# A change to a kernel

A Trainium2 kernel in raw Bass. Each change is traced through the code before it is run; then its result is given, and at the end why.

## The inputs

From the reference program:

~~~python
D_MODEL = 1024
BATCH = 1
SEQ = 1024
DEPTH = 1
CHUNK = 64
WINDOW = 128
WIN_CHUNKS = WINDOW // CHUNK
HEAD_DIM = 64
N_Q_HEADS = 8
N_KV_HEADS = 2
GQA_GROUP = N_Q_HEADS // N_KV_HEADS
ATTN_WIDTH = N_Q_HEADS * HEAD_DIM
KV_WIDTH = N_KV_HEADS * HEAD_DIM
ROPE_THETA = 10000.0
SSM_WIDTH = D_MODEL // 2
SSM_GROUP = 16
SSM_GROUPS = SSM_WIDTH // SSM_GROUP
SSM_STATE = 64
DT_MIN = 0.001
DT_MAX = 0.1
MEM_LEN = 256
X_HEADS = 4
X_HEAD_DIM = 128
X_WIDTH = X_HEADS * X_HEAD_DIM
N_BRANCH = 3
D_FF = 4 * D_MODEL
EPS = 1e-6
NEG_INF = -1e30
_IN_SIZES = [ATTN_WIDTH, KV_WIDTH, KV_WIDTH, SSM_WIDTH, X_WIDTH, N_BRANCH * D_MODEL]
_IN_SPLITS = [int(v) for v in np.cumsum(_IN_SIZES)[:-1]]
IN_COLS = int(sum(_IN_SIZES))
kernel_name = 'chunk_causal_hybrid_swa_s5_memxattn_block'
~~~

The reference program's inputs, by name, type and shape:

~~~text
x: float32 [1, 1024, 1024]
mem: float32 [1, 256, 1024]
positions: int32 [1, 1024]
g_mix_pre: float32 [1, 1024]
g_mix_post: float32 [1, 1024]
g_mem: float32 [1, 1024]
g_mlp_pre: float32 [1, 1024]
g_mlp_post: float32 [1, 1024]
sinks: float32 [1, 8]
w_in: float32 [1, 1024, 4864]
w_mem_kv: float32 [1, 1024, 1024]
ssm_A_re: float32 [1, 32, 64]
ssm_A_im: float32 [1, 32, 64]
ssm_log_dt: float32 [1, 32]
ssm_B_re: float32 [1, 32, 64, 16]
ssm_B_im: float32 [1, 32, 64, 16]
ssm_C_re: float32 [1, 32, 16, 64]
ssm_C_im: float32 [1, 32, 16, 64]
ssm_D: float32 [1, 512]
w_glu: float32 [1, 512, 1024]
w_branch_attn: float32 [1, 512, 1024]
w_branch_ssm: float32 [1, 512, 1024]
w_branch_mem: float32 [1, 512, 1024]
w_out: float32 [1, 1024, 1024]
w_up: float32 [1, 1024, 4096]
w_down: float32 [1, 4096, 1024]
~~~

## The kernel

This version passes the check below. Parts that the changes do not touch are left out, as marked.

~~~python
from contextlib import ExitStack, contextmanager
import numpy as np
import concourse.bass as bass
from concourse import mybir
P = 128
D = 1024
L = 1024
KT = D // P
NT = L // P
MEM = 256
HD = 64
CH = 64
NCH = L // CH
W512 = 512
BT = W512 // P
XH = 4
DFF = 4096
EPS = 1e-6
STEP = 8
NC8 = L // STEP
NPAIR = 16
SG = 16
ST = 64
RP = 4
C_V, C_U, C_QX, C_G = 640, 768, 1280, 1792
UNIT = 2048
# ... lines 27 to 33 stand in the diff
OUT_ORDER = ["w0", "w1", "w2", "h0", "w3", "h1", "w4", "h2", "w5", "h3", "w6", "h4", "w7", "h5", "h6", "h7"]
FIRST = {}
_n = 0
for _name, _count in STAGES:
    FIRST[_name] = _n
# ... lines 39 to 60 left out
def score_event(e):
    return FIRST[f"ssc{e // 8}"] + e % 8
ROPE = [0, 2, 4, 6, 8, 1, 3, 5, 7, 9]
def pv_event(g, part):
# ... lines 65 to 74 stand in the diff
SCALE_AFTER = {5: (0, 1), 8: (2, 3), 12: (4, 5), 13: (6,)}
UP_PRODUCTS = [("uP1", 0, 0), ("uP2", 1, 1), ("uP6", 3, 2), ("uP5", 2, 3), ("uP7", 4, 0), ("uP3", 5, 1), ("uP4", 6, 2)]
DOWN_PRODUCTS = [("dP1", 0, 1, 3), ("dP5", 2, 2, 0), ("dP6", 3, 3, 1), ("dP3", 0, 5, 2), ("dP7", 2, 6, 0), ("dP2", 1, 4, 1), ("dP4", 0, 7, 2)]
# ... lines 78 to 83 left out
def out_event(kind, t, e):
    if kind == "h" and t > 5:
        return FIRST["upA"] + 2 + 3 * (t - 6) + e
    return FIRST["out"] + 2 * OUT_ORDER.index(f"{kind}{t}") + e
# ... lines 88 to 91 left out
def hybrid_layer(nc, a, out):
# ... lines 93 to 96 left out
    with ctx:
        def sb(name, shape, dt=f32, stack=ctx):
            return stack.enter_context(nc.sbuf_tensor(name, shape, dt))
        def sem(name):
            return ctx.enter_context(nc.semaphore(name))
# ... lines 102 to 122 left out
        hThi = sb("hThi", [P, KT, L], f32r)
        hTlo = sb("hTlo", [P, KT, L], f32r)
        tok = sb("tok", [P, 4096])
        yst = sb("yst", [P, 4, 512])
        yst2 = yst[:, 0:2, :]
# ... lines 128 to 135 left out
        with ExitStack() as att:
            with overlay() as ov:
                kmT = ov("kmT", [P, XH, MEM])
            vm_hi = sb("vm_hi", [P, 2, W512], f32r, att)
            with overlay() as ov:
                vm = ov("vm", [P, 2, W512])
            vm_lo = sb("vm_lo", [P, 2, W512], f32r, att)
            kT = sb("kT", [P, L], f32, att)
            vT = sb("vT", [P, L], f32, att)
            with overlay() as ov:
                memT = ov("memT", [P, KT, MEM])
                xst = ov("xst", [P, 5, D])
                hst = ov("hst", [P, 2, D])
                gpre = ov("gpre", [P, D])
                gmem = ov("gmem", [P, D])
                gload, gT, ones = gmem[0:KT, 0:P], gmem[:, P:P + KT], gmem[:, 2 * P:3 * P]
                diag, scale = gmem[:, 3 * P:5 * P], gmem[:, 5 * P:7 * P]
                junk = ov("junk", [P, D])
            with overlay() as ov:
                with overlay() as ov2:
                    prob = ov2("prob", [P, 16, 512])
                    pT = ov2("pT", [P, 2, 2, 512])
                prob_low = ov("prob_low", [P, 16, 512], f32r)
                pT_hi = ov("pT_hi", [P, 2, 2, 512], f32r)
                with overlay() as ov2:
                    cosT = ov2("cosT", [P, L])
                    sinT = ov2("sinT", [P, L])
                with overlay() as ov2:
                    vwin = ov2("vwin", [P, NCH, P])
        with overlay() as ov:
            sB = ov("sB", [P, 2, NPAIR, SG])
# ... lines 167 to 181 stand in the diff
            t4 = ov("t4", [P, 512])
        with overlay() as ov:
# ... lines 184 to 190 stand in the diff
            return prob_low[:, 8 * hf + h // 2:8 * hf + h // 2 + 7:2, c:c + P]
        xtile = lambda idx: xst[:, idx % 9, :] if idx % 9 < 5 else tok[:, (idx % 9 - 5) * D:(idx % 9 - 4) * D]
        def mem_w(s):
            halves = [kT[:, :], vT[:, :]] if s == 2 else                 [(raw[:, s, :] if s < 2 else yst[:, :, :].rearrange("p a b -> p (a b)"))[:, h * 1024:h * 1024 + 1024] for h in range(2)]
            return [v.rearrange("p (k c) -> p k c", k=KT // 2) for v in halves]
        qwin = tok[:, :].rearrange("p (a n h c) -> p a h n c", a=2, n=NCH, h=2)
# ... lines 197 to 204 stand in the diff
        u_dram = nc.dram_tensor("u_scratch", (4, P, L), f32, kind="Internal").ap()
        s_dram = nc.dram_tensor("s_scratch", (4, P, L), f32, kind="Internal").ap()
        k_dram = nc.dram_tensor("kernel_scratch", (4, RP, 2, SG, P), f32, kind="Internal").ap()
        psum = ctx.enter_context(nc.psum_tensor("bank", [P, 8, 512], f32))
        banks = [psum[:, b, :] for b in range(8)]
        bank_full = [sem(f"bank_full{b}") for b in range(8)]
        bank_free = [sem(f"bank_free{b}") for b in range(8)]
# ... lines 212 to 223 left out
        trig_arg, trig_done = sem("trig_arg"), sem("trig_done")
        x_exp, x_prob = sem("x_exp"), sem("x_prob")
# ... lines 226 to 232 stand in the diff
        y_hi, y_lo = sem("y_hi"), sem("y_lo")
        s5_in, s5_small_in = sem("s5_in"), sem("s5_small_in")
# ... lines 235 to 265 left out
        def wait_free(eng, n, it=0, per=0):
            if n >= 8:
                eng.wait_ge(bank_free[n % 8], n // 8 + it * (per // 8))
        def wait_full(eng, n, it=0, per=0):
            eng.wait_ge(bank_full[n % 8], n // 8 + 1 + it * (per // 8))
        def wait_taken(eng, n, it=0, per=0):
            eng.wait_ge(bank_free[n % 8], n // 8 + 1 + it * (per // 8))
# ... lines 273 to 283 left out
        def prep_lo(dve, u, it=0, per=0):
            hi, lo = parts(u)
            dve.wait_ge(w_hi, u + 1 - U_QX + it * per)
            nc.vector.tensor_tensor(lo, raw[:, u % 2, :], hi.bitcast(f32), sub).then_inc(w_lo, 1)
# ... lines 288 to 294 left out
        h_dram = nc.dram_tensor("h_scratch", (5, 2, P, 4, 512), f32r, kind="Internal").ap()
# ... lines 296 to 348 left out
        def _(sp):
            def load(u, pieces, it=0, per=0):
# ... lines 351 to 354 left out
                for dst, src in pieces:
                    sp.dma_start(dst, src).then_inc(w_loaded[u % 2], 16)
# ... lines 357 to 369 left out
            for s in range(4):
                src = a["w_mem_kv"][0][:, s * 256:(s + 1) * 256].rearrange("(k p) c -> p k c", p=P)
                for h, v in enumerate(mem_w(s)):
                    sp.dma_start(v, src[:, 4 * h:4 * h + 4, :]).then_inc(mem_w_in[s], 16)
# ... lines 374 to 379 left out
            for s in range(2):
                u = U_Q + s
                v = raw[:, u % 2, :].rearrange("p (k i j c) -> p k i j c", k=KT, i=2, j=2)
                src = w_in[:, 0:512].rearrange("(k p) (j i c) -> p k i j c", p=P, j=2, c=HD)
# ... lines 384 to 389 left out
            def kernel_matrix(r):
# ... lines 391 to 397 left out
                sp.wait_ge(k_stored, 16 * RP * (r + 1))
                src = k_dram[r].rearrange("q g c x -> c (q g) x")
                for j in range(STEP):
                    sp.dma_start(Mt[SG * j:SG * j + SG, :, SG * j:P], src[:, :, 0:P - SG * j]).then_inc(k_loaded, 16)
# ... lines 402 to 440 left out
            for s in range(2):
                u = U_GLU + s
                v = raw[:, u % 2, :].rearrange("p (k h c) -> p k h c", k=BT, h=2)
                src = a["w_glu"][0].rearrange("(k p) (h c) -> p k h c", p=P, h=2)
# ... lines 445 to 482 left out
        def _(pool):
# ... lines 484 to 497 left out
            g.dma_start(yst2[:, :, :].rearrange("p a b -> p (a b)").bitcast(i32),
# ... lines 499 to 503 left out
            def gates_out(i, pieces=range(4)):
                for gp in range(4 * i + pieces[0], 4 * i + pieces[-1] + 1):
                    b, d, h = gate_piece(gp)
                    wait_taken(pool, FIRST[f"g{i}"] + gp % 4)
                    g.dma_start(g_dram[b, d, :, h * 512:h * 512 + 512], scr[:, gp % 2, :]).then_inc(g_sent[gp % 2], 16)
            for q in range(8):
# ... lines 510 to 526 stand in the diff
            def y_piece(pc):
                if pc >= 4:
                    pool.wait_ge(y_lo, pc - 3)
                b, half, k = pc // 8, pc % 8 // 4, pc % 4
                g.dma_start(yst[:, k, :], y_dram[b, k, :, half * 512:half * 512 + 512]).then_inc(y_loaded[k], 16)
            def gate_back(i):
                if i >= 4:
# ... lines 534 to 541 stand in the diff
            pool.wait_ge(s_stored, 16 * 4 * STEP)
            for s in range(2):
                pool.wait_ge(g_sent[s], 16 * 22)
            gates_out(11, range(2))
            for i in range(4):
                gate_back(i)
            gates_out(11, range(2, 4))
# ... lines 549 to 636 left out
        def _(act):
            A = nc.scalar
            def copy_out(n, dst, src=None):
                wait_full(act, n)
                A.activation(dst, banks[n % 8][:, :] if src is None else src, ACT.Copy).then_inc(bank_free[n % 8], 1)
# ... lines 642 to 655 left out
            def memory(s, i):
                n = mem_event(s, i)
                wait_full(act, n)
                A.activation(vm[:, i, (s - 2) * 256:(s - 1) * 256], banks[n % 8][:, 0:256], ACT.Copy, scale=rs[:, i:i + 1])\
                    .then_inc(bank_free[n % 8], 1)
# ... lines 661 to 702 left out
            for i, e in enumerate(X_ORDER):
                wait_taken(act, FIRST["xsc"] + i)
                A.activation(prob[:, e, :], prob[:, e, :], ACT.Exp).then_inc(x_exp, 1)
            A.activation(vm_hi[:, :, :], vm[:, :, :], ACT.Copy).then_inc(vm_high, 1)
            def turn(i):
                e = ROPE[i]
                src = qwin[:, e // 4, (e // 2) % 2, 8 * (e % 2):8 * (e % 2) + 8, :] if e < 8 else \
                    kT[:, 512 * (e % 2):512 * (e % 2) + 512].rearrange("p (n c) -> p n c", c=CH)
                dst = scr[:, i % 2, :].rearrange("p (n c) -> p n c", c=CH)
                for part in range(2):
                    wait_taken(act, FIRST["q"] + e // 2 * 2 + part)
# ... lines 714 to 719 left out
            for s in range(2):
                n0 = FIRST["q"] + 4 * s
                prep_hi(act, U_Q + s + 1, n0 - 1)
                for i in range(2):
                    for half in range(2):
                        n = n0 + 2 * i + half
                        copy_out(n, qwin[:, s, i, :, :].rearrange("p n (c j) -> p j n c", j=STEP)[:, 4 * half:4 * half + 4, :, :],
# ... lines 727 to 732 left out
            for half in range(2):
                n = n0 + half
                copy_out(n, kT[:, :].rearrange("p (c j) -> p j c", j=STEP)[:, 4 * half:4 * half + 4, :],
# ... lines 736 to 748 left out
            for q in range(8):
                if q < 7:
                    p_hi_of(q + 1)
                if q >= 2:
                    act.wait_ge(y_sent[q % 2], 16 * (q // 2))
                copy_out(FIRST["xpv"] + pv_event(q, 2), yst2[:, q % 2, :])
            turn(8)
            turn(9)
            def gates(i, between=None, halfway=None):
                n0 = FIRST[f"g{i}"]
                prep_hi(act, U_GATE[i] + 1, n0 - 1)
                if between:
                    between()
                for gp in range(4 * i, 4 * i + 4):
                    n = n0 + gp % 4
                    if gp >= 2:
                        act.wait_ge(g_sent[gp % 2], 16 * (gp // 2))
                    wait_full(act, n)
                    A.activation(scr[:, gp % 2, :], banks[n % 8][:, :], ACT.Sigmoid).then_inc(bank_free[n % 8], 1)
                    if halfway and gp % 4 == 1:
                        halfway()
            gates(0, lambda: act.wait_ge(rope_done, 10))
            for e in range(4):
                copy_out(FIRST["vwin"] + e, vwin[:, 4 * e:4 * e + 4, :].rearrange("p n d -> p (n d)"))
            for e in range(16):
                act.wait_ge(sink_arg, e + 1)
                pe4 = prob[:, e, :].rearrange("p (s k) -> p s k", s=4)
                if e < 2:
                    A.activation(pe4[:, 0:2, 0:64], pe4[:, 0:2, 0:64], ACT.Exp)
                    A.activation(pe4[:, 2:4, :], pe4[:, 2:4, :], ACT.Exp).then_inc(s_exp, 1)
                else:
                    A.activation(prob[:, e, :], prob[:, e, :], ACT.Exp).then_inc(s_exp, 1)
            A.activation(sinkx[:, :, :], sinkx[:, :, :], ACT.Exp).then_inc(sink_exp, 1)
            n0 = FIRST["u"]
            for s in range(2):
                prep_hi(act, U_U + s + 1, n0 - 1 + s)
# ... lines 785 to 795 stand in the diff
                wait_full(act, n)
# ... lines 797 to 802 stand in the diff
                A.activation(u_rows[:, r, :], u_rows[:, r, :], ACT.Gelu_apprx_tanh).then_inc(gelu_done, 1)
            for r in range(4):
                n0 = FIRST[f"s5a{r}"]
                for ri in range(2):
                    copy_out(n0 + ri, wT[:, ri, :, :].rearrange("p g c -> p (g c)"))
                gates(3 + 2 * r)
# ... lines 809 to 811 left out
                gates(4 + 2 * r)
                for e in range(2):
                    n = FIRST[f"s5y{r}"] + e
                    copy_out(n, uT[:, r, :, :].rearrange("p (q g) x -> p g q x", g=2)[:, e],
# ... lines 816 to 831 left out
            gates(11, first_pieces, last_pieces)
# ... lines 833 to 841 left out
            for s in range(2):
                n0 = FIRST["glu"] + 8 * s
                prep_hi(act, U_GLU + s + 1, n0 - 1)
                for j in range(4):
                    n = n0 + 2 * j + 1
                    wait_full(act, n)
                    A.activation(scr[:, j % 2, :], banks[n % 8][:, :], ACT.Sigmoid).then_inc(bank_free[n % 8], 1)
# ... lines 849 to 867 left out
            def square2(kind, src, column):
# ... lines 869 to 873 left out
                A.activation(flat, src, ACT.Square, accum_out=sumsq[:, column:column + 1]).then_inc(sq_o if kind == "o" else sq_x, 1)
# ... lines 875 to 908 left out
            def plain_mlp():
                for pc, (s, c, h) in enumerate(UP_FIRST):
# ... lines 911 to 919 left out
                    A.activation(scr[:, pc % 2, :], banks[n % 8][:, :], ACT.Relu).then_inc(bank_free[n % 8], 1)
# ... lines 921 to 1039 left out
        def _(dve):
            V = nc.vector
            issued = [0]
            def mark(ins):
                issued[0] += 1
                ins.then_inc(chain, 1)
            def settle():
                dve.wait_ge(chain, issued[0])
            def do(ins):
                mark(ins)
                settle()
# ... lines 1051 to 1094 left out
            def norm_lo(idx):
                for e in range(2):
# ... lines 1097 to 1099 left out
                    V.tensor_tensor(hTlo[sl], banks[n % 8][:, :].rearrange("p (k t) -> p k t", k=4), hThi[sl].bitcast(f32), sub)\
                        .then_inc(bank_free[n % 8], 1)
            def scaled_keys(s, i):
                n = mem_event(s, i)
                wait_full(dve, n)
                V.tensor_tensor(kmT[:, 2 * s + i, :], banks[n % 8][:, 0:256], scale, mul).then_inc(bank_free[n % 8], 1)
            wait_full(dve, GAIN_EVENT)
            V.tensor_copy(gT, banks[GAIN_EVENT][:, 0:KT]).then_inc(bank_free[GAIN_EVENT], 1)
            wait_taken(dve, GAIN_EVENT)
            for e in range(2):
                for idx in range(2):
                    n = norm_event(idx, e)
                    wait_full(dve, n)
                    V.tensor_tensor(memT[:, 4 * e:4 * e + 4, idx * P:(idx + 1) * P], banks[n % 8][:, :].rearrange("p (k t) -> p k t", k=4),
                                    gT[:, 4 * e:4 * e + 4].unsqueeze(2).to_broadcast([P, 4, P]), mul).then_inc(bank_free[n % 8], 1)
# ... lines 1115 to 1168 left out
            for i, e in enumerate(X_ORDER):
# ... lines 1170 to 1175 left out
                V.scalar_tensor_tensor(out=prob[:, e, :].rearrange("p (h m) -> p h m", h=2), in0=ps, scalar=XS,
                                       in1=m2.unsqueeze(2).to_broadcast([P, 2, MEM]), op0=mul, op1=sub).then_inc(bank_free[n % 8], 1)
# ... lines 1178 to 1191 left out
            V.tensor_tensor(vm_lo[:, :, :], vm[:, :, :], vm_hi[:, :, :].bitcast(f32), sub).then_inc(vm_low, 1)
            def rope(i):
# ... lines 1194 to 1198 left out
                mark(V.tensor_tensor(scr[:, i % 2, :], scr[:, i % 2, :], sinT[:, half], mul))
                mark(V.tensor_tensor(qk, qk, by_chunk(cosT[:, half]), mul))
# ... lines 1201 to 1205 left out
            prep_lo(dve, U_KV + 1)
            def p_low_of(q):
                for m in range(2):
                    n = FIRST["xpv"] + pv_event(q, m)
                    dve.wait_ge(p_high, 2 * q + m + 1)
                    V.tensor_tensor(p_low(q, m), banks[n % 8][:, :].rearrange("p (t c) -> p t c", t=4),
                                    pT_hi[:, q % 2, m, :].rearrange("p (t c) -> p t c", t=4).bitcast(f32), sub).then_inc(bank_free[n % 8], 1)
            for i in range(2, 7):
# ... lines 1214 to 1216 left out
                if i > 4:
                    n = FIRST["kv"] + i - 3
                    wait_full(dve, n)
                    V.tensor_copy(vT[:, :].rearrange("p (c j) -> p j c", j=STEP)[:, 4 * i - 20:4 * i - 16, :],
                                  banks[n % 8][:, :].rearrange("p (j c) -> p j c", j=4)).then_inc(bank_free[n % 8], 1)
# ... lines 1222 to 1226 left out
            for e in range(16):
                if e == 8:
                    rope(8)
                    rope(9)
                    prep_lo(dve, U_GATE[0] + 1)
                n = score_event(e)
                j = e % 2
                ps = banks[n % 8][:, :].rearrange("p (s k) -> p s k", s=4)
                pe4 = prob[:, e, :].rearrange("p (s k) -> p s k", s=4)
# ... lines 1236 to 1238 left out
                for lo, hi, nk in parts:
                    mark(V.reduce_max(m4[:, lo:hi], ps[:, lo:hi, 0:nk], AX.X))
# ... lines 1241 to 1244 left out
                for lo, hi, nk in parts:
                    ins = V.scalar_tensor_tensor(out=pe4[:, lo:hi, 0:nk], in0=ps[:, lo:hi, 0:nk], scalar=SS,
                                                 in1=m4[:, lo:hi].unsqueeze(2).to_broadcast([P, hi - lo, nk]), op0=mul, op1=sub)
                ins.then_inc(bank_free[n % 8], 1)
                V.tensor_tensor(sinkx[:, e, :].rearrange("p (s a) -> p s a", s=2), sk,
                                m4.rearrange("p (s a) -> p s a", s=2), sub).then_inc(sink_arg, 1)
            def s_normalise(e):
# ... lines 1252 to 1257 stand in the diff
                do(V.tensor_tensor(d4, d4, sinkx[:, e, :], add))
                do(V.reciprocal(d4, d4))
                for lo, hi, nk in parts:
                    ins = V.tensor_tensor(pe4[:, lo:hi, 0:nk], pe4[:, lo:hi, 0:nk],
                                          d4[:, lo:hi].unsqueeze(2).to_broadcast([P, hi - lo, nk]), mul)
                ins.then_inc(s_prob, 1)
            dve.wait_ge(sink_exp, 1)
            prep_lo(dve, U_U + 1)
            for e in range(16):
# ... lines 1267 to 1272 stand in the diff
            do(V.memset(pwF[:, 0, :, 0:1], 1.0))
            do(V.memset(pwF[:, 1, :, 0:1], 0.0))
# ... lines 1275 to 1282 left out
            for j in range(8):
                mark(V.tensor_copy(pwR[:, :, :, j], pwF[:, :, :, 7 - j]))
# ... lines 1285 to 1303 left out
            cur = [cos, sin]
            for k in range(3 + 6):
# ... lines 1306 to 1324 stand in the diff
            t512 = [tt[:, :].rearrange("p (a b c) -> p a b c", a=RP, b=8) for tt in temps]
            def make_x(r):
                pr = slice(RP * r, RP * r + RP)
                cmul([Xp[:, ri, :, 0:P].rearrange("p a (b c) -> p a b c", b=8) for ri in range(2)],
                     [pwR[:, ri, pr, :].unsqueeze(3).to_broadcast([P, RP, 8, SG]) for ri in range(2)],
# ... lines 1330 to 1335 stand in the diff
                pr = slice(RP * r, RP * r + RP)
                ap = [pwF[:, ri, pr, 1:9].unsqueeze(3).to_broadcast([P, RP, 8, SG]) for ri in range(2)]
                cc = [cpk[:, ri, pr, :].unsqueeze(2).to_broadcast([P, RP, 8, SG]) for ri in range(2)]
                cav = [ca[:, ri, :, :].rearrange("p a (b c) -> p a b c", b=9) for ri in range(2)]
                if r:
                    for e in range(2):
                        wait_full(dve, FIRST[f"s5y{r - 1}"] + e)
# ... lines 1343 to 1348 stand in the diff
                mark(V.scalar_tensor_tensor(out=cav[1][:, :, 1:9, :], in0=t512[2], scalar=-1.0, in1=t512[3], op0=mul, op1=sub))
                settle()
                dve.sem_inc(s5_ca, 1)
                mark(V.memset(E[:, 0, :, 0:1], 1.0))
                mark(V.memset(E[:, 1, :, 0:1], 0.0))
                mark(V.tensor_copy(E[:, :, :, 1], rotF[:, :, 0, pr]))
                settle()
                for k in range(1, 7):
                    w = 1 << k
# ... lines 1358 to 1363 stand in the diff
                    wait_full(dve, n)
                    q = slice(2 * e, 2 * e + 2)
                    w = [banks[n % 8][:, :].rearrange("p (a ri c) -> p ri a c", a=2, ri=2)[:, ri] for ri in range(2)]
                    t = [tt[:, 256 * e:256 * e + 256].rearrange("p (a b) -> p a b", a=2) for tt in temps]
                    for k, (x, y) in enumerate(((0, 0), (1, 1), (1, 0), (0, 1))):
                        mark(V.tensor_tensor(t[k], w[x], E[:, y, q, :], mul))
                    settle()
                    mark(V.tensor_tensor(v5[:, 0, q, :], t[0], t[1], add))
                    mark(V.tensor_tensor(v5[:, 1, q, :], t[2], t[3], sub))
                    dve.sem_inc(bank_free[n % 8], 1)
                settle()
                for ri in range(2):
                    for q in range(RP):
                        mark(V.tensor_tensor_scan(z5[:, ri, q, :], rho[:, RP * r + q:RP * r + q + 1].to_broadcast([P, NC8]),
                                                  v5[:, ri, q, :], 0.0, mul, add))
                settle()
                c127 = NC8 - 1
                cmul([xs[:, ri, :, 1:NC8] for ri in range(2)], [E[:, ri, :, 0:c127] for ri in range(2)],
                     [z5[:, ri, :, 0:c127] for ri in range(2)],
                     [tt[:, 0:RP * c127].rearrange("p (a b) -> p a b", a=RP) for tt in temps])
                dve.sem_inc(s5_xs, 1)
                dve.wait_ge(skip_in, 256)
                if r:
                    dve.wait_ge(k_stored, 16 * RP * r)
                for g in range(2):
# ... lines 1389 to 1391 left out
                    V.scalar_tensor_tensor(out=kst[:, g, 0:SG], in0=id16, scalar=skip[:, 2 * r + g:2 * r + g + 1],
                                           in1=banks[n % 8][:, 0:SG], op0=mul, op1=add).then_inc(bank_free[n % 8], 1)
                if r < 3:
                    make_x(r + 1)
                prep_lo(dve, U_GATE[4 + 2 * r] + 1)
            prep_lo(dve, U_GATE[11] + 1)
# ... lines 1398 to 1412 left out
            for s in range(2):
                prep_lo(dve, U_MERGE_A + s + 1)
                if s:
                    yg_low()
                for j in range(8):
# ... lines 1418 to 1421 left out
                    V.tensor_tensor(acc[:, d, h], banks[n % 8][:, :], tok[:, (d % 4) * L + h.start:(d % 4) * L + h.stop], mul)\
                        .then_inc(merged, 1)
                    dve.wait_ge(merged, 8 * s + j + 1)
                    dve.sem_inc(bank_free[n % 8], 1)
                    if s:
                        y_piece(8 + j, hThi[:, 4:8, :], hTlo[:, 4:8, :])
            for s in range(2):
                prep_lo(dve, U_GLU + s + 1)
                for j in range(4):
# ... lines 1431 to 1434 left out
                    V.tensor_tensor(yst[:, j, :], banks[n % 8][:, :], scr[:, j % 2, :], mul).then_inc(bank_free[n % 8], 1)
# ... lines 1436 to 1440 left out
            for b, (stage, u) in enumerate((("mergeM", U_MERGE_M), ("mergeS", U_MERGE_S))):
                dve.wait_ge(merged, 16 * (b + 1))
                for s in range(2):
                    prep_lo(dve, u + s + 1)
                    for j in range(8):
# ... lines 1446 to 1449 left out
                        V.tensor_tensor(scr[:, j % 2, :], banks[n % 8][:, :], tok[:, (d % 4) * L + h.start:(d % 4) * L + h.stop], mul)\
                            .then_inc(bank_free[n % 8], 1)
# ... lines 1452 to 1477 left out
            def h2_lo(t):
                for e in range(2):
# ... lines 1480 to 1482 left out
                    V.tensor_tensor(hTlo[sl], banks[n % 8][:, :].rearrange("p (k t) -> p k t", k=4), hThi[sl].bitcast(f32), sub)\
                        .then_inc(bank_free[n % 8], 1)
# ... lines 1485 to 1523 left out
            def plain_mlp():
# ... lines 1525 to 1539 left out
                for s in range(2):
                    for t in range(NT):
# ... lines 1542 to 1546 left out
                        V.tensor_tensor(acc[:, t, h], banks[n % 8][:, :], acc[:, t, h], add).then_inc(bank_free[n % 8], 1)
# ... lines 1548 to 1598 left out
            def join(k):
                part = (c21, c22, c12)[k]
                V.tensor_tensor(part, part, common, add).then_inc(joined, 1)
# ... lines 1602 to 1714 left out
            for i, (t, s) in enumerate(LAST_DOWN):
# ... lines 1716 to 1718 left out
                V.tensor_tensor(a[:, h], banks[n % 8][:, :], a[:, h], add).then_inc(bank_free[n % 8], 1)
# ... lines 1720 to 1733 left out
        def _(pe):
            T = nc.tensor
# ... lines 1736 to 1745 left out
            def transposes(n, srcs, dsts=None, by=ident[:, :]):
                wait_free(pe, n)
                for i, src in enumerate(srcs):
                    ins = T.transpose(banks[n % 8][:, i * P:i * P + P] if dsts is None else dsts[i], src, by)
                ins.then_inc(bank_full[n % 8], 1)
# ... lines 1751 to 1779 left out
            T.matmul(banks[SCALE_EVENT][:, 0:256], ones, diag, start=True, stop=True).then_inc(bank_full[SCALE_EVENT], 1)
# ... lines 1781 to 1840 left out
            def x_transposes(q):
                h, hf = q // 2, q % 2
                for m in range(2):
                    c = (h % 2) * 256 + m * P
                    transposes(FIRST["xpv"] + pv_event(q, m), [prob[:, 2 * (4 * hf + t) + h // 2, c:c + P] for t in range(4)])
# ... lines 1846 to 1861 left out
            gates = lambda i, pieces=range(4): project(U_GATE[i], FIRST[f"g{i}"], pieces)
            def window_scores(first):
                for e in range(first, first + 8, 2):
                    for j in range(2):
                        wait_free(pe, score_event(e + j))
                    for sl in range(4):
                        ch, pair = e + sl // 2, sl % 2
                        k0, nk = (0, 64) if ch == 0 else (64 * (ch - 1), P)
                        for j in range(2):
                            rows = slice(64 * j, 64 * j + 64)
                            ins = T.matmul(banks[score_event(e + j) % 8][:, sl * P:sl * P + nk], qflat[rows, pair, ch, :],
                                           kT[rows, k0:k0 + nk], start=True, stop=True)
                            if sl == 3:
                                ins.then_inc(bank_full[score_event(e + j) % 8], 1)
            pe.wait_ge(rope_done, 5)
            window_scores(0)
            gates(0)
            for n in (FIRST["kv"] + 2, FIRST["kv"] + 3):
                wait_taken(pe, n)
            for e in range(4):
                starts = [max(0, 64 * (4 * e + i - 1)) for i in range(4)]
                transposes(FIRST["vwin"] + e, [vT[:, s0:s0 + P] for s0 in starts])
            pe.wait_ge(rope_done, 10)
            window_scores(8)
            for s in range(2):
# ... lines 1887 to 1889 left out
                for i in range(STEP):
# ... lines 1891 to 1893 left out
                    ins = product(banks[n % 8][:, :], lambda k: (hi[:, k, c], lo[:, k, c]),
                                  lambda k: (hThi[:, BT * s + k, t], hTlo[:, BT * s + k, t]), BT, start=s == 0, stop=s == 1)
# ... lines 1896 to 1931 stand in the diff
                for ri in range(2):
                    transposes(n0 + ri, [Xp[:, ri, q, 0:P] for q in range(RP)])
                gates(3 + 2 * r, range(1))
# ... lines 1935 to 1937 left out
                for e in range(2):
                    n = n0 + 2 + e
                    wait_free(pe, n)
                    for q in range(2):
                        for ri in range(2):
                            for g in range(2):
                                ins = T.matmul(banks[n % 8][64 * g:64 * g + 64, (2 * q + ri) * P:(2 * q + ri) * P + P],
# ... lines 1945 to 1951 left out
                for ri in range(2):
                    for pr in range(RP):
                        for g, rows in enumerate(halves):
                            n = FIRST[f"s5m{r}"] + g
                            ins = T.matmul(banks[n % 8][32 * pr:32 * pr + 32, 0:P], Xp[rows, ri, pr, 6 * SG:8 * SG],
                                           ca[rows, ri, pr, 0:8 * SG], start=ri == 0, stop=ri == 1)
                            if pr == RP - 1 and ri:
                                ins.then_inc(bank_full[n % 8], 1)
                gates(3 + 2 * r, range(1, 4))
                gates(4 + 2 * r)
# ... lines 1962 to 1967 left out
                cols = [slice(pr * P, pr * P + P) for pr in range(RP)]
                for pr in range(RP):
                    for ri in range(2):
                        for g, rows in enumerate(halves):
                            T.matmul(banks[(FIRST[f"s5y{r}"] + g) % 8][:, cols[pr]], ca[rows, ri, pr, SG:9 * SG], xs[rows, ri, pr, :],
                                     start=pr == 0 and ri == 0, stop=False, skip_group_check=True)
                for g in range(2):
                    n = FIRST[f"s5y{r}"] + g
                    for pr in range(RP):
                        ins = T.matmul(banks[n % 8][:, cols[pr]], Mt[:, 2 * pr + g, :], uT[:, r, 2 * pr + g, :],
                                       start=False, stop=True, skip_group_check=True)
                    ins.then_inc(bank_full[n % 8], 1)
            gates(11)
# ... lines 1981 to 2075 left out
            def up_phase(m):
# ... lines 2077 to 2080 left out
                for name, j, place in UP_PRODUCTS:
# ... lines 2082 to 2087 left out
                    for part in range(2):
                        if h is turn:
                            pe.wait_ge(turn_in[part], 32 * (1 + use) + 96 * m)
                        if h is kept3:
                            pe.wait_ge(third_in[part], 32)
                        if h is kept2:
                            pe.wait_ge(kept_in[part], 32 + 32 * m)
# ... lines 2095 to 2161 left out
~~~

## The check

Each version is built for the chip and then run in the instruction-level simulator with its race detector on. The run must end, and the outputs must be finite and agree with the reference within bounds. A version can fail by a data race, a semaphore race, a deadlock, NaN or inf, wrong values, a read of memory that it has not written, or a refusal by the build. The simulator fills memory that was never written with NaN and refuses most reads of bytes that still belong to an earlier tile.

## Change 1, to the kernel above

~~~diff
--- before.py
+++ after.py
@@ -27,7 +27,7 @@
 U_MEM, U_QX, U_Q, U_KV, U_U, U_MERGE_A, U_GLU, U_MERGE_M, U_MERGE_S, U_OUT, U_MLP = 0, 4, 6, 8, 10, 23, 25, 27, 29, 31, 35
 U_GATE = [9, 12, 13] + list(range(14, 23))
 STAGES = [("front", 26), ("qx", 12), ("spar", 1), ("xsc", 16), ("q", 8), ("kv", 4), ("xpv", 24), ("ssc0", 8), ("g0", 4), ("vwin", 4),
-          ("ssc1", 8), ("u", 8), ("g1", 4), ("spv", 24), ("g2", 4), ("spc", 2), ("s5a0", 4), ("g3", 4),
+          ("ssc1", 8), ("u", 8), ("g1", 4), ("g2", 4), ("spc", 2), ("spv", 8), ("s5a0", 4), ("g3", 4),
           ("s5m0", 2), ("g4", 4), ("s5y0", 2), ("s5a1", 4), ("g5", 4), ("s5m1", 2), ("g6", 4), ("s5y1", 2), ("s5a2", 4),
           ("g7", 4), ("s5m2", 2), ("g8", 4), ("s5y2", 2), ("s5a3", 4), ("g9", 4), ("s5m3", 2), ("g10", 4), ("s5y3", 2), ("g11", 4), ("mergeA", 16),
           ("glu", 16), ("mergeM", 16), ("mergeS", 16), ("out", 28), ("upA", 4), ("mlp", 192)]
@@ -65,10 +65,6 @@
     if part < 2:
         return part if g == 0 else 2 + 3 * (g - 1) + part
     return 4 + 3 * g if g < 7 else 23
-def spv_event(g, part):
-    if part < 2:
-        return (2 * g if g < 4 else 10 + 2 * (g - 4) if g < 6 else 16 + 2 * (g - 6)) + part
-    return (8, 9, 14, 15, 20, 21, 22, 23)[g]
 LAST_DOWN = [(0, 0), (1, 0), (2, 0), (0, 1), (1, 1), (2, 1)] + [(t, s) for t in range(3, 8) for s in range(2)]
 ROOTS = [(0, 1), (2, 3), (4, 5), (6,)]
 ROOT_AFTER = {4: 0, 7: 1, 11: 2, 13: 3}
@@ -167,15 +163,17 @@
             Bb = ov("Bb", [P, 2, NPAIR, SG])
             cpk = ov("cpk", [P, 2, NPAIR, SG])
             kst = ov("kst", [P, 2, P])
-            free_k = ov("free_k", [P, 2304])
+            craw = ov("craw", [P, 2, RP, 2, ST])
             Xp = ov("Xp", [P, 2, RP, P])
+            room = ov("room", [P, 256])
+            xs = ov("xs", [P, 2, RP, NC8])
             ca = ov("ca", [P, 2, RP, 9 * SG])
             Mt = ov("Mt", [P, 2 * RP, P])
             wT = ov("wT", [P, 2, RP, P])
             E = ov("E", [P, 2, RP, NC8])
             v5 = ov("v5", [P, 2, RP, NC8])
             z5 = ov("z5", [P, 2, RP, NC8])
-            xs = ov("xs", [P, 2, RP, NC8])
+            room2 = ov("room2", [P, 896])
             t1 = ov("t1", [P, 512])
             t2 = ov("t2", [P, 512])
             t3 = ov("t3", [P, 512])
@@ -184,7 +182,9 @@
             yhi = ov("yhi", [P, BT, L], f32r)
             ylo = ov("ylo", [P, BT, L], f32r)
             acc = ov("acc", [P, KT, L])
-        pTs = [pT[:, 0, :, :], pT[:, 1, :, :], kmT[:, :, :].rearrange("p (a h) m -> p a (h m)", a=2), vm[:, :, :]]
+        blocks = pT[:, :, :, :].rearrange("p a b c -> p a (b c)")
+        prob_of = lambda q: prob[:, 2 * q:2 * q + 2, :].rearrange("p e c -> p (e c)")
+        y_slots = [yst2[:, 0, :], yst2[:, 1, :]] + [xs[:, h, :, :].rearrange("p r n -> p (r n)") for h in range(2)]
         def p_low(q, m):
             h, hf = q // 2, q % 2
             c = (h % 2) * 256 + m * P
@@ -197,8 +197,8 @@
         qflat = tok[:, :].rearrange("p (a n x) -> p a n x", a=2, n=NCH)
         u_rows = tok[:, :].rearrange("p (r x) -> p r x", r=4)
         uT = tok[:, :].rearrange("p (r g c) -> p r g c", r=4, g=2 * RP)
-        craw = z5[:, :, :, :].rearrange("p a r (d x) -> p a r d x", d=2)
         sload = scr[0:NPAIR, 0, 0:384].rearrange("p (a x) -> p a x", a=3)
+        p_dram = nc.dram_tensor("prob_scratch", (8, P, L), f32, kind="Internal").ap()
         y_dram = nc.dram_tensor("y_scratch", (2, BT, P, L), f32, kind="Internal").ap()
         g_dram = nc.dram_tensor("gate_scratch", (3, KT, P, L), f32, kind="Internal").ap()
         x1_dram = nc.dram_tensor("x1_scratch", (2, P, D), f32, kind="Internal").ap()
@@ -226,7 +226,8 @@
         vm_high, vm_low, p_high = sem("vm_high"), sem("vm_low"), sem("p_high")
         s_exp, s_prob, sink_arg, sink_exp = sem("s_exp"), sem("s_prob"), sem("sink_arg"), sem("sink_exp")
         turned, rope_done = sem("turned"), sem("rope_done")
-        y_sent = [sem(f"y_sent{s}") for s in range(2)]
+        y_sent = [sem(f"y_sent{s}") for s in range(4)]
+        blocks_turned, blocks_out, p_back = sem("blocks_turned"), [sem(f"blocks_out{s}") for s in range(2)], sem("p_back")
         g_sent = [sem(f"g_sent{s}") for s in range(2)]
         gate_in = [sem(f"gate_in{s}") for s in range(4)]
         y_loaded = [sem(f"y_loaded{s}") for s in range(4)]
@@ -510,17 +511,31 @@
                 wait_taken(pool, FIRST["xpv"] + pv_event(q, 2))
                 g.dma_start(y_dram[1, q // 2, :, (q % 2) * 512:(q % 2) * 512 + 512], yst2[:, q % 2, :]).then_inc(y_sent[q % 2], 16)
             gates_out(0)
-            gates_out(1)
-            for q in range(8):
-                wait_taken(pool, FIRST["spv"] + spv_event(q, 2))
-                g.dma_start(y_dram[0, :, :, q * P:(q + 1) * P].rearrange("i p t -> p i t"),
-                            yst2[:, q % 2, :].rearrange("p (i t) -> p i t", i=4)).then_inc(y_sent[q % 2], 16)
+            for e in range(14, 16):
+                wait_full(pool, score_event(e))
             for k, name in enumerate(("ssm_B_re", "ssm_B_im")):
                 g.dma_start(sB[:, k, :, :], a[name][0].rearrange("(k g) p c -> (g p) k c", g=2)).then_inc(s5_in, 16)
             for k, name in enumerate(("ssm_C_re", "ssm_C_im")):
                 for d in range(2):
                     g.dma_start(craw[:, k, :, d, :], a[name][0].rearrange("(r g) o p -> (g o) r p", r=4)).then_inc(s5_in, 16)
+            def blocks_back(q):
+                pool.wait_ge(blocks_out[q % 2], 16 * (q // 2 + 1))
+                src = p_dram[q].rearrange("(a s) (b x) -> b s a x", a=4, b=4)
+                for b in range(4):
+                    g.dma_start(prob_of(q)[32 * b:32 * b + 32, :].rearrange("s (a x) -> s a x", a=4), src[b]).then_inc(p_back, 16)
+            for q in range(8):
+                pool.wait_ge(blocks_turned, q + 1)
+                g.dma_start(p_dram[q], blocks[:, q % 2, :]).then_inc(blocks_out[q % 2], 16)
+                if q:
+                    blocks_back(q - 1)
+            gates_out(1, range(1))
+            blocks_back(7)
+            gates_out(1, range(1, 4))
             gates_out(2)
+            for q in range(8):
+                wait_taken(pool, FIRST["spv"] + q)
+                g.dma_start(y_dram[0, :, :, q * P:(q + 1) * P].rearrange("i p t -> p i t"),
+                            y_slots[q % 4].rearrange("p (i t) -> p i t", i=4)).then_inc(y_sent[q % 4], 16)
             for r in range(4):
                 gates_out(3 + 2 * r)
                 gates_out(4 + 2 * r)
@@ -534,8 +549,8 @@
                     pool.wait_ge(merged, 2 * (i - 3))
                 b = (0, 2, 1)[i // 8]
                 g.dma_start(tok[:, (i % 4) * L:(i % 4 + 1) * L], g_dram[b, i % 8]).then_inc(gate_in[i % 4], 16)
-            for s in range(2):
-                pool.wait_ge(y_sent[s], 128)
+            for s in range(4):
+                pool.wait_ge(y_sent[s], 16 * (6 if s < 2 else 2))
             pool.wait_ge(s5_xs, 4)
             for pc in range(8):
                 y_piece(pc)
@@ -785,11 +800,6 @@
             for i in range(STEP):
                 copy_out(n0 + i, u_rows[:, i // 2, (i % 2) * 512:(i % 2) * 512 + 512])
             gates(1)
-            for q in range(8):
-                for nn in range(2):
-                    n = FIRST["spv"] + spv_event(q, nn)
-                    nk = 64 if q == 0 and nn == 0 else P
-                    copy_out(n, pTs[q % 4][0:nk, nn, :], banks[n % 8][0:nk, :])
             gates(2)
             for ri in range(2):
                 n = FIRST["spc"] + ri
@@ -797,6 +807,12 @@
                 src = banks[n % 8][:, :].rearrange("p (k g o) -> p g k o", g=2, o=SG)
                 A.activation(cpk[0:64, ri, :, :], src[0:64, 0, :, :], ACT.Copy)
                 A.activation(cpk[64:P, ri, :, :], src[64:P, 1, :, :], ACT.Copy).then_inc(bank_free[n % 8], 1)
+            for q in range(8):
+                n = FIRST["spv"] + q
+                if q < 2 or q > 3:
+                    act.wait_ge(y_sent[q % 4], 16 * (4 if q < 2 else 5 if q < 6 else 1))
+                copy_out(n, y_slots[q % 4].rearrange("p (i s t) -> p s i t", i=4, s=2),
+                         banks[n % 8][:, :].rearrange("p (s i t) -> p s i t", s=2, i=4))
             def gelu(r):
                 for e in range(2):
                     wait_taken(act, FIRST[f"s5y{r}"] + e)
@@ -1252,6 +1268,8 @@
                 pe4 = prob[:, e, :].rearrange("p (s k) -> p s k", s=4)
                 parts = [(0, 2, 64), (2, 4, P)] if e < 2 else [(0, 4, P)]
                 d4 = den[:, 4 * e:4 * e + 4]
+                if e < 2:
+                    mark(V.memset(pe4[:, 0:2, 64:P], 0.0))
                 for lo, hi, nk in parts:
                     mark(V.reduce_sum(d4[:, lo:hi], pe4[:, lo:hi, 0:nk], AX.X))
                 settle()
@@ -1267,6 +1285,14 @@
                 if e == 12:
                     prep_lo(dve, U_U + 2)
                 s_normalise(e)
+                if e % 2:
+                    q = e // 2
+                    dve.wait_ge(s_prob, e + 1)
+                    if q >= 2:
+                        dve.wait_ge(blocks_out[q % 2], 16 * (q // 2))
+                    V.transpose(blocks[:, q % 2, :].rearrange("p (b t r) -> p t b r", b=4, t=8),
+                                prob_of(q).rearrange("p (t b s) -> p t b s", t=8, b=4)).then_inc(blocks_turned, 1)
+            prep_lo(dve, U_GATE[1] + 1)
             temps = (mx, den, sinkx[:, :, :].rearrange("p a b -> p (a b)"), small[:, 8:12, :].rearrange("p a b -> p (a b)"))
             dve.wait_ge(s5_trig_done, 2)
             sin, cos, mag = sm[4], sm[5], sm[6]
@@ -1306,19 +1332,11 @@
                 nxt = ([sm[9], sm[10]] if k % 2 == 0 else [sm[1], sm[2]]) if k < 2 else [rotF[:, ri, k - 2, :] for ri in range(2)]
                 cmul(nxt, cur, cur, t16)
                 cur = nxt
-            prep_lo(dve, U_GATE[1] + 1)
-            for q in range(8):
-                n = FIRST["spv"] + spv_event(q, 2)
-                wait_full(dve, n)
-                dve.wait_ge(y_sent[q % 2], 16 * (q // 2 + 4))
-                V.tensor_copy(yst2[:, q % 2, :].rearrange("p (i s t) -> p s i t", i=4, s=2),
-                              banks[n % 8][:, :].rearrange("p (s i t) -> p s i t", s=2, i=4)).then_inc(bank_free[n % 8], 1)
             dve.wait_ge(skip_zero, 1)
             do(V.reduce_sum(id16, ident[:, :].rearrange("p (m c) -> p c m", c=SG), AX.X))
-            do(V.memset(Mt[:, :, :], 0.0))
-            do(V.memset(xs[:, :, :, 0:1], 0.0))
-            prep_lo(dve, U_GATE[2] + 1)
             dve.wait_ge(s5_in, 96)
+            for h in range(2):
+                dve.wait_ge(blocks_out[h], 64)
             temps = (t1, t2, t3, t4)
             cmul([Bb[:, ri, :, :] for ri in range(2)], [sm[7 + ri].unsqueeze(2).to_broadcast([P, NPAIR, SG]) for ri in range(2)],
                  [sB[:, ri, :, :] for ri in range(2)], [tt[:, 0:256].rearrange("p (a b) -> p a b", b=SG) for tt in temps])
@@ -1330,6 +1348,7 @@
                      [Bb[:, ri, pr, :].unsqueeze(2).to_broadcast([P, RP, 8, SG]) for ri in range(2)], t512)
                 dve.sem_inc(s5_x, 1)
             make_x(0)
+            prep_lo(dve, U_GATE[2] + 1)
             for ri in range(2):
                 wait_taken(dve, FIRST["spc"] + ri)
             for r in range(4):
@@ -1343,6 +1362,9 @@
                 for k, (x, y) in enumerate(((0, 0), (1, 1), (0, 1), (1, 0))):
                     mark(V.tensor_tensor(t512[k], ap[x], cc[y], mul))
                 settle()
+                if r == 0:
+                    for q in range(8):
+                        wait_full(dve, FIRST["spv"] + q)
                 mark(V.tensor_copy(cav[0][:, :, 0, :], cpk[:, 0, pr, :]))
                 mark(V.tensor_scalar(cav[1][:, :, 0, :], cpk[:, 1, pr, :], -1.0, None, mul))
                 mark(V.tensor_tensor(cav[0][:, :, 1:9, :], t512[0], t512[1], sub))
@@ -1358,6 +1380,11 @@
                     cmul([E[:, ri, :, w:2 * w] for ri in range(2)], [E[:, ri, :, 0:w] for ri in range(2)],
                          [rotF[:, ri, k, pr].unsqueeze(2).to_broadcast([P, RP, w]) for ri in range(2)],
                          [tt[:, 0:RP * w].rearrange("p (a b) -> p a b", a=RP) for tt in temps])
+                if r == 0:
+                    for h in range(2, 4):
+                        dve.wait_ge(y_sent[h], 32)
+                    do(V.memset(xs[:, :, :, 0:1], 0.0))
+                    do(V.memset(Mt[:, :, :], 0.0))
                 prep_lo(dve, U_GATE[3 + 2 * r] + 1)
                 for e in range(2):
                     n = FIRST[f"s5a{r}"] + 2 + e
@@ -1896,36 +1923,25 @@
                     if s:
                         ins.then_inc(bank_full[n % 8], 1)
             gates(1)
-            pe.wait_ge(s_prob, 16)
+            gates(2)
+            pe.wait_ge(s5_in, 96)
+            for ri in range(2):
+                transposes(FIRST["spc"] + ri, [craw[:, ri, r, :, :].rearrange("p d x -> p (d x)") for r in range(4)])
             for e in range(4):
                 wait_taken(pe, FIRST["vwin"] + e)
-            def s_transposes(q):
-                for nn in range(2):
-                    n = FIRST["spv"] + spv_event(q, nn)
-                    nk = 64 if q == 0 and nn == 0 else P
-                    transposes(n, [prob[:, 2 * q + ja // 2, (2 * nn + ja % 2) * P:(2 * nn + ja % 2) * P + nk] for ja in range(4)],
-                               [banks[n % 8][0:nk, ja * P:ja * P + P] for ja in range(4)])
-            s_transposes(0)
-            s_transposes(1)
+            pe.wait_ge(p_back, 16 * 4 * 8)
             for q in range(8):
-                if q % 2 == 0 and q < 6:
-                    s_transposes(q + 2)
-                    s_transposes(q + 3)
-                n = FIRST["spv"] + spv_event(q, 2)
-                for nn in range(2):
-                    wait_taken(pe, FIRST["spv"] + spv_event(q, nn))
+                n = FIRST["spv"] + q
+                turned_p = prob_of(q).rearrange("p (a t r) -> p t a r", a=4, t=8)
                 wait_free(pe, n)
                 for nn in range(2):
                     nk = 64 if q == 0 and nn == 0 else P
                     for j in range(2):
-                        ins = T.matmul(banks[n % 8][64 * j:64 * j + 64, nn * 256:nn * 256 + 256],
-                                       vwin[0:nk, 2 * q + nn, 64 * j:64 * j + 64], pTs[q % 4][0:nk, nn, j * 256:j * 256 + 256],
+                        t0 = 4 * j + 2 * nn
+                        ins = T.matmul(banks[n % 8][64 * j:64 * j + 64, nn * 256:nn * 256 + 256].rearrange("p (t a r) -> p t a r", t=2, a=4),
+                                       vwin[0:nk, 2 * q + nn, 64 * j:64 * j + 64], turned_p[0:nk, t0:t0 + 2, :, :],
                                        start=True, stop=True)
                 ins.then_inc(bank_full[n % 8], 1)
-            gates(2)
-            pe.wait_ge(s5_in, 96)
-            for ri in range(2):
-                transposes(FIRST["spc"] + ri, [craw[:, ri, r, :, :].rearrange("p d x -> p (d x)") for r in range(4)])
             for r in range(4):
                 n0 = FIRST[f"s5a{r}"]
                 pe.wait_ge(s5_x, r + 1)
~~~

### Trace

1. Inventory of the hunks.
   - STAGES: `spv` goes from 24 events to 8 and moves behind `g2` and `spc`. `spv_event` goes.
   - S5 overlay: `craw`, `room`, `xs` and `room2` are placed anew, and `free_k` goes.
   - `blocks`, `prob_of`, `y_slots` replace `pTs`. `p_dram` is added. `y_sent` has four semaphores; `blocks_turned`, `blocks_out[2]` and `p_back` are new.
   - Pool: S5 loads come earlier; there is a DRAM round trip per q; `gates_out(1)` is split; the y stores use four slots.
   - ACT: the pT copies go, and spv evacuation comes in.
   - DVE: a memset, a 32x32 transpose per q, moved `prep_lo`, moved memsets, new waits.
   - PE: no probability transposes; matmuls read turned `prob`.

2. Banks. The stages from g1 to spc held 4+24+4+2 = 34 events; g1, g2, spc, spv now hold 18. The difference of 16 keeps every later event on its bank, and thresholds follow FIRST. spv0's predecessor in its bank is g1+2, and spv6 and spv7 follow spc0 and spc1. ACT frees all of these before its spv loop, so `wait_free` there needs nothing later.

3. Addresses, in bytes from the start of the attention region, assuming that an overlay gives its space back at exit (the helper is left out).
   - kmT/vm_hi 0–4096, vm/vm_lo to 8192, kT to 12288, vT to 16384, prob to 49152, pT to 57344, vwin to 65536.
   - New S5: sB to 2048, Bb 4096, cpk 6144, kst 7168, craw 11264, Xp 15360, room 16384, xs 20480, ca 25088, Mt 29184, wT 33280, E 37376, v5 41472, z5 45568, room2 49152, t1–t4 57344.
   - So craw and Xp lie on kT/vT, xs is exactly prob of q=0, t1–t4 are exactly pT, and vwin is untouched.

4. Do the early sB and craw loads hit live data? Pool first does `wait_full(pool, score_event(e))` for 14 and 15. The Trainium skill's TensorE page says MATMULs complete in program order, so the xpv reads of vm, the vT transposes and every kT read are finished. make_x(0) writes Xp only after `dve.wait_ge(s5_in, 96)`, six DMAs of 16, issued behind that same wait. Those bytes are dead.

5. Layout of the transpose. Input column is (t,b,s), output column (b,t,r). The VectorE page says this transpose works on 32x32 blocks only, and each innermost run here is 32. Partition 32a+s, column 256b+32t+r holds P[row 32a+r, tile t, key 32b+s].
   - `"(a s) (b x) -> b s a x"` with src[b] goes to partitions 32b+s, column 256a+x. `prob_of(q)` then holds at key partition 32b+s the column (a,t,r).
   - The view `p t a r` gives tile t with rows 32a+r in order. Old tiles were event 2q+j, slice 2nn+ja%2; that is t = 4j+2nn and the next one, which equals `t0:t0 + 2`. The PSUM column order is unchanged.
   - Both matmul patterns are [nk or 64, 2, 4, 32], 256 columns. That matches the old count.

6. Unwritten keys. For e=0,1, slices 0:2, columns 64:128 are not scored. `mark(V.memset(pe4[:, 0:2, 64:P], 0.0))` precedes a `settle()`, and ACT writes only 0:64 there, finished by `sink_exp`. The transposed zeros land on partitions 64–127, which the q=0, nn=0 matmul with nk=64 does not read.

7. Normalise to transpose. `dve.wait_ge(s_prob, e + 1)` at e=1 waits for 2, at e=15 for 16. For e<2 the increment sits on the second of two normalising instructions; the VectorE queue is strict FIFO, and all 16 increments come from it. Slot reuse: q=2 waits blocks_out[0] ≥ 16; q=7 waits blocks_out[1] ≥ 48. Pool sends q only after `blocks_turned` q+1, so two DMAs of one parity never overlap and no partial counts mix.

8. Round trip. `blocks_back(q)` waits 16*(q//2+1): q=0 16, q=7 64. The write over `prob_of(q)` follows the transpose through blocks_turned and blocks_out. PE waits 16*4*8 = 512 = 8*4 DMAs of 16, the full total, so shared in-flight increments cannot deceive it.

9. y slots. xpv leaves y_sent[0..1] at 64 each. spv q=0,1 wait 64; q=4,5 wait 80; q=6,7 wait 16 on [2],[3]; q=2,3 wait nothing. Is xs free at q=2? `copy_out` waits for spv2 full, after spv0, the last reader of prob q=0. Finals are 96,96,32,32, equal to 16*(6 or 2), before `y_piece` reads y_dram or writes yst.

10. S5 writes over prob and pT. t1–t4 are first used after `blocks_out[h] ≥ 64`, four sends each. ca, E, v5 and z5 come after the loop `wait_full(dve, FIRST["spv"] + q)`. The xs and Mt memsets come after y_sent[2..3] ≥ 32. Mt lies under prob e=4,5, already read. SP loads Mt only after k_stored, which hangs on kst written later in the same DVE iteration. ACT writes wT after s5a0, behind spv on PE.

11. Deadlock walk. Unit 12 lo is made at e==12 and needs w_hi from ACT's u stage, reached once sink_exp is issued. Transposes wait on Pool, which has passed gates_out(0) and the scores. ACT g1's third piece needs Pool's piece 4, issued after blocks_turned 8; DVE reaches that without g1. Piece 5 follows `blocks_back(7)`, which needs only a DMA.
    - Unit 13 lo comes straight after the loop, so PE's gates(2) runs. Unit 14 lo waits for ACT's prep_hi at the start of gates(2), which needs g1 full. spc, spv, the y sends and the DVE waits then follow with no edge back to DVE.

12. Later overlay. yhi 0–16384 now covers Xp and ylo covers xs. First pieces run in ACT's gates(11), after `prep_hi(act, U_GATE[11] + 1, n0 - 1)`, whose event is the last s5y3; its body is left out. If that waits for the event, Xp, xs, ca and Mt are all read by then. DVE's `prep_lo(dve, U_GATE[11] + 1)` waits on that w_hi before its later part.

13. Legality. `V.transpose` takes [P,8,4,32] patterns, fp32, SBUF to SBUF; the Trainium skill does not say whether a stepped output is refused. DMA patterns in the hunks step partitions only in dim 0, with contiguous runs. The ACT copy writes SBUF from PSUM. Six new semaphores are added; the total cannot be formed from the printed lines.

14. Weighing. No fault was found. The riskiest new access is ACT's write into xs over prob, closed by `wait_full` on spv2; next is the stepped transpose output, which rests on the builder. The forecast is a pass, with residual doubt on that operand and on the left-out overlay and prep bodies.

Verdict before the run: it passes the check (chance of passing: 78 in 100).

### Result

The version passed the check. It also gave the right result on a Trainium2 chip.

## Why change 1 passed

A near version read memory that it had not written, or went out of bounds:

~~~text
RuntimeError: Attempt to read data for sbuf tensor prob (id: 39) accessed memory that's potentially conflicting with
  - prob_low (line 95, 
~~~

From that version to this one:

~~~diff
--- before.py
+++ after.py
@@ -1269,4 +1269,6 @@
                 parts = [(0, 2, 64), (2, 4, P)] if e < 2 else [(0, 4, P)]
                 d4 = den[:, 4 * e:4 * e + 4]
+                if e < 2:
+                    mark(V.memset(pe4[:, 0:2, 64:P], 0.0))
                 for lo, hi, nk in parts:
                     mark(V.reduce_sum(d4[:, lo:hi], pe4[:, lo:hi, 0:nk], AX.X))
~~~

The most fragile place is the first window. For q=0 the old `s_transposes` read only `nk` = 64 columns per tile when nn=0, so columns 64:128 of slices 0 and 1 in e=0 and 1 were not read there. The change replaces that with one `V.transpose` over all 1024 columns of `prob_of(q)`. No window score, Exp or normalise line writes those columns: `parts` gives slices 0:2 only 64 keys. Their last writer is `prob_low`, an overlay of the same bytes.

`mark(V.memset(pe4[:, 0:2, 64:P], 0.0))` claims them for `prob` first. It comes before a `settle()`, and `dve.wait_ge(s_prob, e + 1)` then precedes the transpose.

The near version lacks only those two lines. Its message reports a read of `prob` over bytes of `prob_low`. It does not name the instruction; likely it is the q=0 transpose, the one printed reader of those columns between the `prob_low` writes and the DMA that writes `prob_of(0)` back.

The rule comes from the message and the stated check: most reads of bytes that still belong to an earlier tile are refused. By the code, the moved values land on partitions 64–127 of tiles 0, 1, 4 and 5, which the matmul with `0:nk` skips, so wrong values on a chip are unlikely; the near version on a chip is not run.

The trace in hindsight. The forecast was right. Step 6 decided it: it found the unscored columns, the memset and the unread partitions, though step 14 ranked other accesses as riskier.

Step 3 is false in "craw and Xp lie on kT/vT": by its own addresses craw runs 7168–11264, so its first 1024 bytes lie in the vm/vm_lo space below 8192. Step 4's wait covers those reads too.

Step 10 is false in "Mt lies under prob e=4,5": Mt at 25088–29184 is 8704–12800 within prob, so it also covers 512 bytes of e=6. The wait for all eight spv events still protects it.

Steps 3 and 12 rested on left-out overlay and prep lines. The result settles step 13's doubt about the stepped transpose output, in the simulator and on the chip.

To carry over. When a partial read of a tile becomes a whole-tile read, as with this block transpose, check for each first-window column which line last wrote it under that tensor's own name, even where the result is later discarded.
